# A change to a kernel

A Trainium2 kernel in raw Bass. Each change is traced through the code before it is run; then its result is given, and at the end why.

## The inputs

From the reference program:

~~~python
D_MODEL = 1024
BATCH = 1
SEQ = 1024
DEPTH = 1
PLE_DIM = 256
EPS = 1e-6
N_HEADS = 8
QK_NOPE = 64
QK_ROPE = 32
QK_HEAD = QK_NOPE + QK_ROPE
V_HEAD = 64
Q_LORA = 256
KV_LORA = 128
ROPE_THETA = 10000.0
Q_BLOCK = 128
ATTN_WIDTH = N_HEADS * V_HEAD
POOL_WINDOWS = (2, 4, 8, 16)
POOL_GROUPS = 4
POOL_WIDTH = 512
POOL_GROUP_DIM = POOL_WIDTH // POOL_GROUPS
N_EXPERTS = 32
TOP_K = 4
D_EXPERT = 1024
SWIGLU_ALPHA = 1.702
SWIGLU_LIMIT = 7.0
EXPERT_BLOCK = 128
IN_SPLITS = (Q_LORA, Q_LORA + KV_LORA, Q_LORA + KV_LORA + QK_ROPE,
             Q_LORA + KV_LORA + QK_ROPE + POOL_WIDTH)
IN_PROJ_WIDTH = Q_LORA + KV_LORA + QK_ROPE + POOL_WIDTH + 2 * D_MODEL
kernel_name = "hybrid_mla_pool_moe_ple_block"
~~~

The reference program's inputs, by name, type and shape:

~~~text
x: float32 [1, 1024, 1024]
p: float32 [1, 1, 1024, 256]
positions: int32 [1, 1024]
g_mix: float32 [1, 1024]
w_in: float32 [1, 1024, 2976]
g_q_lat: float32 [1, 256]
w_q_b: float32 [1, 256, 768]
g_kv_lat: float32 [1, 128]
w_kv_b: float32 [1, 128, 1024]
g_q_head: float32 [1, 96]
g_k_nope: float32 [1, 64]
g_k_rope: float32 [1, 32]
w_pool: float32 [1, 4, 128, 128]
pool_scale: float32 [1, 512]
w_attn_out: float32 [1, 512, 1024]
w_pool_out: float32 [1, 512, 1024]
w_o: float32 [1, 1024, 1024]
g_ffn: float32 [1, 1024]
w_router: float32 [1, 1024, 32]
b_router: float32 [1, 32]
w_gate_up: float32 [1, 32, 1024, 2048]
b_gate_up: float32 [1, 32, 2048]
w_down: float32 [1, 32, 1024, 1024]
b_down: float32 [1, 32, 1024]
g_ple: float32 [1, 1024]
w_ple_gate: float32 [1, 1024, 1024]
w_ple: float32 [1, 256, 1024]
~~~

## The kernel

This version passes the check below. Parts that the changes do not touch are left out, as marked.

~~~python
from contextlib import ExitStack
import numpy as np
import concourse.bass as bass
from concourse import mybir
ALU = mybir.AluOpType
ACT = mybir.ActivationFunctionType
AX = mybir.AxisListType
F32 = mybir.dt.float32
BF16 = mybir.dt.bfloat16
I32 = mybir.dt.int32
U32 = mybir.dt.uint32
P = 128
# ... lines 13 to 16 left out
TOP_K = 4
POOL_WINDOWS = (2, 4, 8, 16)
NEG = -1e30
BANK = 512
# ... lines 21 to 24 left out
def two_stage_loop(eng, tiles, lead, follow):
    lead(0, 0)
    with eng.Fori(0, tiles // 2 - 1) as i:
        for b in (0, 1):
            lead(2 * i + (b + 1), 1 - b)
            follow(2 * i + b, b)
    lead(tiles - 1, 1)
    follow(tiles - 2, 0)
    follow(tiles - 1, 1)
# ... lines 34 to 62 left out
def pair_loop(eng, tiles, body, first=0):
# ... lines 64 to 66 left out
def view(arena, start, *dims):
    flat = arena[:, start:start + int(np.prod(dims))]
    if len(dims) == 1:
        return flat
    names = "abc"[:len(dims)]
    return flat.rearrange(
        f"p ({' '.join(names)}) -> p {' '.join(names)}", **{n: d for n, d in zip(names, dims)})
def build(nc, x, p, positions, g_mix, w_in, g_q_lat, w_q_b, g_kv_lat, w_kv_b, g_q_head, g_k_nope,
          g_k_rope, w_pool, pool_scale, w_attn_out, w_pool_out, w_o, g_ffn, w_router, b_router,
          w_gate_up, b_gate_up, w_down, b_down, g_ple, w_ple_gate, w_ple, out):
    S, D = x.shape[1:]
    T = S // P
    K = D // P
    QL, KL = g_q_lat.shape[1], g_kv_lat.shape[1]
    HD = g_q_head.shape[1]
    NOPE, ROPE = g_k_nope.shape[1], g_k_rope.shape[1]
    HALF = ROPE // 2
    H = w_q_b.shape[2] // HD
    V = w_kv_b.shape[2] // H - NOPE
    LAT = QL + KL + ROPE
    G, C = w_pool.shape[1:3]
    POOL = G * C
    GATE_A = LAT + POOL
    GATE_P = GATE_A + D
    E = w_router.shape[2]
    FF = w_down.shape[2]
    KF = FF // P
    PLE = p.shape[3]
    KP = PLE // P
# ... lines 96 to 101 left out
    w_in, w_q_b, w_kv_b, w_attn_out, w_pool_out, w_o = (
        a[0] for a in (w_in, w_q_b, w_kv_b, w_attn_out, w_pool_out, w_o))
    w_gate_up, w_down, w_ple_gate, w_ple, p2d = w_gate_up[0], w_down[0], w_ple_gate[0], w_ple[0], p[0, 0]
# ... lines 105 to 109 left out
    with ExitStack() as top:
        def sb(name, shape, dt=F32, ctx=top):
            return ctx.enter_context(nc.sbuf_tensor(name, shape, dt))
        arena_w = sb("arena_w", [P, 3 * 8192])
        arena_h = sb("arena_h", [P, 8192])
        arena_m = sb("arena_m", [P, 8192])
        arena_a = sb("arena_a", [P, 8192])
        ident = sb("ident", [P, P])
        gain_row = sb("gain_row", [P, D])
        eps = sb("eps", [P, 1])
# ... lines 120 to 123 left out
        bias_gu = sb("bias_gu", [P, E * 2 * KF])
        bias_dn = sb("bias_dn", [P, E * K])
        banks = [top.enter_context(nc.psum_tensor(f"bank{i}", [P, BANK], F32)) for i in range(8)]
        always = top.enter_context(nc.semaphore("always"))
        def wait_value(eng, sem, value):
            if not isinstance(value, int):
                value = eng.to_reg(value)
                eng.wait_ge(always, 1)
            eng.wait_ge(sem, value)
        hT = view(arena_h, 0, K, S)
        mT = view(arena_m, 0, K, S)
        attnT = view(arena_a, 0, KA, S)
        mixedT = view(arena_a, KA * S, KO, S)
        q_full = view(arena_w, 0, T, H, HD)
# ... lines 138 to 143 stand in the diff
            def sem(n):
# ... lines 145 to 158 stand in the diff
                q_tmp = [view(arena_m, 2048 + 768 * b, H, HD) for b in (0, 1)]
                k_tmp = [view(arena_m, 3584 + 512 * b, H, NOPE) for b in (0, 1)]
# ... lines 161 to 178 left out
                cc = view(arena_m, 7168, T, ROPE)
                sn = view(arena_m, 7168 + T * ROPE, T, ROPE)
                pos_i = stat.bitcast(I32)[:, 80:88]
                pos_f = stat[:, 90:98]
                inv = stat[:, 100:116]
                ang, turns, red = (view(arena_m, 2048 + 128 * j, T, HALF) for j in range(3))
                ang_c, turns_c = (view(arena_m, 2048 + 128 * j, T, HALF) for j in (3, 4))
# ... lines 186 to 192 stand in the diff
                n_bias = (E * 2 * KF + E * K) // P
# ... lines 194 to 205 stand in the diff
                                sp.dma_start(xt[b], x2d[bass.ds(i * (2 * P) + b * P, P), :]).then_inc(sem(f"x{b}"), 16)
                    @block.gpsimd
                    def _(pool):
                        pool.memset(eps[:, :], EPS).then_inc(always, 1)
                        pool.memset(ident[:, :], 0.0).then_inc(sem("pc"), 1)
                        pool.iota(iota_e[:, :], pattern=[[1, E]], base=0, channel_multiplier=0,
                                  allow_small_or_imprecise_dtypes=True).then_inc(sem("pc"), 1)
                        for j in range(HALF):
                            f = float(np.float32(ROPE_THETA) ** np.float32(-2 * j / ROPE))
                            pool.memset(inv[:, j:j + 1], f).then_inc(sem("pc"), 1)
# ... lines 216 to 222 stand in the diff
                        pool.dma_start(g_kn, g_k_nope[0].partition_broadcast(P)).then_inc(sem("g_small"), 16)
                        pool.dma_start(g_kr, g_k_rope[0].partition_broadcast(P)).then_inc(sem("g_small"), 16)
                        pool.dma_start(b_rows[:, 0:4, :], b_gate_up[0].rearrange("e (f c) -> (e f) c", c=P)
                                       .rearrange("(j r) c -> r j c", r=P)).then_inc(sem("biases"), 16)
                        pool.dma_start(b_rows[:, 4:6, :], b_down[0].rearrange("e (f c) -> (e f) c", c=P)
                                       .rearrange("(j r) c -> r j c", r=P)).then_inc(sem("biases"), 16)
                        pool.wait_ge(sem("g_small"), 80)
                        pool.wait_ge(sem("angles"), 4)
                        pool.wait_ge(always, 1)
                        pool.sem_inc(sem("rotated"), 2)
                        def rotate(n, b):
# ... lines 234 to 255 left out
                            pool.tensor_tensor(krb[:, 0:HALF], krn[b][:, HALF:ROPE], s_1[:, 0:HALF], ALU.mult).then_inc(sem("pk"), 1)
                            pool.tensor_tensor(krb[:, HALF:ROPE], krn[b][:, 0:HALF], s_1[:, HALF:ROPE], ALU.mult).then_inc(sem("pk"), 1)
# ... lines 258 to 260 left out
                            pool.tensor_copy(k_full[:, bass.ds(n, 1), :, NOPE:HD].rearrange("p o h d -> p (o h) d"),
                                             krr.unsqueeze(1).broadcast_to([P, H, ROPE])).then_inc(sem("rotated"), 1)
# ... lines 263 to 276 stand in the diff
                                t = pe.transpose((TP0, TP1)[k // 4][:, (k % 4) * P:(k % 4 + 1) * P],
# ... lines 278 to 283 stand in the diff
                        def heads(n, b):
# ... lines 285 to 298 left out
                            m.then_inc(sem("q_psum"), 1)
# ... lines 300 to 321 stand in the diff
                            act.activation(hT[:, 0:4, bass.ds(n * P, P)], TP0[:, :].rearrange("p (k t) -> p k t", t=P), ACT.Copy).then_inc(sem("hT_act"), 1)
# ... lines 323 to 329 left out
                        def heads(n, b):
                            wait_value(act, sem("q_psum"), n + 1)
                            for j, bank in enumerate((Q0, Q1)):
                                act.activation(sq_q[:, 4 * j:4 * j + 4, :].rearrange("p h d -> p (h d)"), bank[:, 0:H * HD // 2],
                                               ACT.Square, scale=float(HD) ** -0.5).then_inc(sem("sq"), 1)
                            wait_value(act, sem("kv_psum"), n + 1)
                            for j, bank in enumerate((KV0, KV1)):
                                kv = bank[:, :].rearrange("p (h d) -> p h d", d=NOPE + V)
                                act.activation(sq_k[:, 4 * j:4 * j + 4, :], kv[:, :, 0:NOPE],
                                               ACT.Square, scale=float(NOPE) ** -0.5).then_inc(sem("sq"), 1)
                            for j, bank in enumerate((KV0, KV1)):
                                kv = bank[:, :].rearrange("p (h d) -> p h d", d=NOPE + V)
                                act.activation(v_full[:, bass.ds(n, 1), 4 * j:4 * j + 4, :].rearrange("p o h d -> p (o h) d"),
# ... lines 343 to 353 stand in the diff
                        c3 = float(np.float32(two_pi - c1 - c2))
                        magic = 1.5 * 2.0 ** 23
                        pi_in = float(np.nextafter(np.float32(np.pi), np.float32(0)))
                        dve.wait_ge(sem("pos"), 16)
                        dve.wait_ge(sem("pc"), 2 + HALF)
                        dve.wait_ge(always, 1)
                        dve.tensor_copy(pos_f, pos_i).then_inc(sem("v"), 1)
# ... lines 361 to 382 left out
                        dve.tensor_scalar(red, ang_c, pi_in, -pi_in, ALU.min, ALU.max).then_inc(sem("reduced"), 1)
                        dve.tensor_scalar(ang, ang, pi_in, -pi_in, ALU.min, ALU.max).then_inc(sem("reduced"), 1)
                        def scale(n, b):
                            wait_value(dve, sem("rms"), n + 1)
# ... lines 387 to 395 stand in the diff
                            wait_value(dve, sem("xT_psum"), n + 1)
# ... lines 397 to 402 stand in the diff
                            wait_value(dve, sem("v_rs3"), n + 1)
                            dve.tensor_scalar(latn[b][:, 0:QL], BL[b][:, 0:QL], rs3[:, 0:1], None, ALU.mult)
                            dve.scalar_tensor_tensor(krn[b], BL[b][:, QL + KL:LAT], rs3[:, 2:3], g_kr, ALU.mult, ALU.mult)
                            dve.tensor_scalar(latn[b][:, QL:QL + KL], BL[b][:, QL:QL + KL], rs3[:, 1:2], None, ALU.mult).then_inc(sem("latn"), 1)
# ... lines 407 to 409 left out
                        def heads(n, b):
# ... lines 411 to 422 left out
                            for j, bank in enumerate((KV0, KV1)):
                                kv = bank[:, :].rearrange("p (h d) -> p h d", d=NOPE + V)
                                m = dve.tensor_tensor(k_tmp[b][:, 4 * j:4 * j + 4, :], kv[:, :, 0:NOPE],
                                                      rsh[:, H + 4 * j:H + 4 * j + 4].unsqueeze(2).broadcast_to([P, 4, NOPE]), ALU.mult)
# ... lines 427 to 437 stand in the diff
                pads = [view(arena_w, spare_w + j * (S + PAD), S + PAD) for j in range(3)]
                pooled = [view(arena_m, 5120 + 1024 * b, S) for b in (0, 1)]
                uT, sums = pads[0], pads[1:]
# ... lines 441 to 470 stand in the diff
                            if g >= 2:
# ... lines 472 to 477 left out
                    def _(act):
                        def scaled(g):
# ... lines 480 to 482 left out
                            for h in range(2):
# ... lines 484 to 491 stand in the diff
                                               ACT.Copy).then_inc(sem("u_kept"), 1)
# ... lines 493 to 519 left out
        def attend():
            ctx, sem = stage("att")
            with ctx:
# ... lines 523 to 536 left out
                SCALE = float(1.0 / np.sqrt(HD))
# ... lines 538 to 541 left out
                with nc.Block() as block:
# ... lines 543 to 571 left out
                    def _(pe):
# ... lines 573 to 596 left out
                        def values(h, b, s):
                            wait_value(pe, sem("probT_kept"), kept(h, s))
                            for t in range(s + 1):
                                m = pe.matmul(obank[s // 4][b * V:(b + 1) * V, (s % 4) * P:(s % 4 + 1) * P], vst[b][:, t, :],
                                              probT[s % 2][:, t, :], start=(t == 0), stop=(t == s))
                            if s % 4 == 3:
                                m.then_inc(sem("o_psum"), 1)
# ... lines 604 to 638 left out
                    def _(act):
# ... lines 640 to 643 left out
                        def exps(h, s):
# ... lines 645 to 648 left out
                            if two:
                                act.activation(prob[s % 2][:, 0:BANK], pair[0][:, :], ACT.Exp, bias=negmax[s % 2], scale=SCALE,
                                               accum_out=total[s % 2])
                                act.activation(prob[s % 2][:, BANK:(s + 1) * P], pair[1][:, 0:(s - 3) * P], ACT.Exp, bias=negmax[s % 2],
                                               scale=SCALE, accum_out=total2[s % 2]).then_inc(sem("exps"), 1)
# ... lines 654 to 730 left out
        def merge():
            ctx, sem = stage("merge")
            with ctx:
                WB = 8192
# ... lines 735 to 738 left out
                sig = [[view(arena_w, WB + 6144 + 512 * (2 * n + j), BANK) for j in (0, 1)] for n in (0, 1)]
                prod = [[view(arena_w, WB + 8192 + 512 * (2 * n + j), BANK) for j in (0, 1)] for n in (0, 1)]
                with nc.Block() as block:
                    @block.sync
                    def _(sp):
# ... lines 744 to 747 left out
                        def load(c, b):
                            s = sem(f"w{b}")
                            sp.dma_start(wga[b], w_in[:, columns(GATE_A, c)].rearrange("(k p) n -> p k n", p=P)).then_inc(s, 16)
                            sp.dma_start(wgp[b], w_in[:, columns(GATE_P, c)].rearrange("(k p) n -> p k n", p=P)).then_inc(s, 16)
                            sp.dma_start(wya[b], w_attn_out[:, columns(0, c)].rearrange("(k p) n -> p k n", p=P)).then_inc(s, 16)
                            sp.dma_start(wyp[b], w_pool_out[:, columns(0, c)].rearrange("(k p) n -> p k n", p=P)).then_inc(s, 16)
# ... lines 754 to 789 left out
                                    act.activation(sig[n][j], banks[4 * n + j][:, :], ACT.Sigmoid).then_inc(sem("sig"), 1)
# ... lines 791 to 800 left out
                                wait_value(dve, sem("sig"), 4 * c + (2 * n + 2))
# ... lines 802 to 818 left out
        def route():
            ctx, sem = stage("route")
            with ctx:
                w_out = view(arena_w, 0, K, D)
                xt = [view(arena_a, D * b, D) for b in (0, 1)]
                x1 = [view(arena_a, D * (2 + b), D) for b in (0, 1)]
                h2 = [view(arena_a, D * (4 + b), D) for b in (0, 1)]
                junk = view(arena_a, D * 6, D)
# ... lines 827 to 846 left out
                expo = view(arena_h, 5696, T, TOP_K)
                esum, ersum = view(arena_h, 5728, T), view(arena_h, 5736, T)
# ... lines 849 to 857 stand in the diff
                earlier = sb("r_earlier", [P, P], BF16, ctx=ctx)
# ... lines 859 to 861 left out
                with nc.Block() as block:
# ... lines 863 to 926 left out
                    def _(pe):
                        def project(n, b):
                            wait_value(pe, sem("fetched"), n + 1)
                            for j in (0, 1):
                                for k in range(K):
                                    m = pe.matmul(banks[2 * b + j][:, :], mts[b][:, k, :], w_out[:, k, j * BANK:(j + 1) * BANK],
                                                  start=(k == 0), stop=(k == K - 1))
                            m.then_inc(sem("x1_psum"), 1)
                        def router(n, b):
                            wait_value(pe, sem("h2_ready"), n + 1)
                            for k in range(K):
                                m = pe.transpose((TB0, TB1)[k // 4][:, (k % 4) * P:(k % 4 + 1) * P], h2[b][:, k * P:(k + 1) * P], ident[:, :])
                            m.then_inc(sem("h2T_psum"), 1)
                            wait_value(pe, sem("h2T"), 2 * n + 2)
                            for k in range(K):
                                m = pe.matmul(LG[:, 0:E], h2T[b][:, k, :], w_r[:, k, :], start=(k == 0), stop=(k == K - 1))
                            m.then_inc(sem("logits"), 1)
# ... lines 944 to 952 stand in the diff
                            wait_value(act, sem("x1_sum"), n + 1)
                            act.activation(junk, x1[b], ACT.Square, scale=float(D) ** -0.5, accum_out=ms).then_inc(sem("ms"), 1)
                            wait_value(act, sem("ms"), n + 1)
                            act.activation(rms, ms, ACT.Sqrt, bias=eps[:, :]).then_inc(sem("rms"), 1)
# ... lines 957 to 963 stand in the diff
                    def _(dve):
# ... lines 965 to 973 left out
                        def norm(n, b):
                            wait_value(dve, sem("x1_psum"), n + 1)
                            wait_value(dve, sem(f"x{b}"), 8 * n + (16 - 8 * b))
                            wait_value(dve, sem("rows_free"), n + 1)
                            for j in (0, 1):
                                half = slice(j * BANK, (j + 1) * BANK)
                                m = dve.tensor_tensor(x1[b][:, half], banks[2 * b + j][:, :], xt[b][:, half], ALU.add)
                            m.then_inc(sem("x1_sum"), 1)
                            wait_value(dve, sem("rms"), n + 1)
                            dve.reciprocal(rstd, rms).then_inc(sem("rstd"), 1)
                            wait_value(dve, sem("rstd"), n + 1)
                            dve.scalar_tensor_tensor(h2[b], x1[b], rstd, gain_row[:, :], ALU.mult, ALU.mult).then_inc(sem("h2_ready"), 1)
# ... lines 986 to 1052 left out
                        then(dve.tensor_tensor(oh_all, iota_e[:, :].unsqueeze(1).broadcast_to([P, T * TOP_K, E]),
                                               e_all.rearrange("p t k -> p (t k)").unsqueeze(2).broadcast_to([P, T * TOP_K, E]), ALU.is_equal))
                        then(dve.tensor_tensor(oh_all, oh_all, shift_e.unsqueeze(1).broadcast_to([P, T * TOP_K, E]), ALU.mult))
# ... lines 1056 to 1069 stand in the diff
                xg2 = view(arena_a, D, D)[0:TURN, :]
                y_a = view(arena_a, 2 * D, D)
# ... lines 1072 to 1084 left out
                def n_items(eng):
                    return field(eng, 0, 3, E, E + S * TOP_K // WIDTH)
# ... lines 1087 to 1108 stand in the diff
                        sp.wait_ge(sem("ple"), 48)
                    @block.gpsimd
                    def _(pool):
                        def gather(i):
                            slot = field(pool, i, 1, 0, SLOTS - WIDTH)
                            pool.dma_start(idx_a, list_dram[bass.ds(slot, P), :]).then_inc(sem("idx"), 16)
                            pool.dma_start(idx_b, list_dram[bass.ds(slot + P, REST), :]).then_inc(sem("idx"), 16)
# ... lines 1116 to 1125 left out
                    def _(pe):
# ... lines 1127 to 1143 left out
                        def item(i, width):
                            wait_value(pe, sem("xT_act"), 2 * i + 2)
                            wait_value(pe, sem("xT_dve"), 2 * i + 2)
# ... lines 1147 to 1153 stand in the diff
                                    for k in range(K):
                                        m = pe.matmul(GU[f % 3][:, to:to + width], w[c][:, k, at:at + P], xT[:, k, 0:width],
                                                      start=(k == 0), stop=(k == K - 1), skip_group_check=True)
                                m.then_inc(sem("gu_psum"), 1)
                            pe.reg_mov(width_ahead, field(pe, i + 1, 2, 0, WIDTH))
                            turn_x(i + 1)
                            wait_value(pe, sem("act"), KF * i + KF)
# ... lines 1161 to 1167 stand in the diff
                                    wait_value(pe, sem("xT_act"), 2 * i + 4)
# ... lines 1169 to 1173 left out
                                m.then_inc(sem("dn_psum"), 1)
# ... lines 1175 to 1177 left out
                        def turn_y(i, d, rest):
# ... lines 1179 to 1181 left out
                            at = slice((d % 4) * P, (d % 4 + 1) * P)
# ... lines 1183 to 1203 left out
                    def _(act):
# ... lines 1205 to 1211 left out
                        with act.Fori(0, n) as i:
# ... lines 1213 to 1216 left out
                            for half in (0, 1):
                                wait_value(act, sem("y_psum"), K * i + 4 * (half + 1))
                                at = slice(half * BANK, (half + 1) * BANK)
# ... lines 1220 to 1250 left out
                                wait_value(dve, sem("gu_psum"), KF * i + (f + 1))
# ... lines 1252 to 1260 left out
                                wait_value(dve, sem("dn_psum"), K * i + (d + 1))
# ... lines 1262 to 1266 left out
        def combine():
            ctx, sem = stage("comb")
            with ctx:
                w_gate = view(arena_h, 0, K, D)
                w_emb = view(arena_m, 4096, KP, D)
# ... lines 1272 to 1280 stand in the diff
                TB0, TB1, TP = banks[0:3]
                gate_bank, emb_bank = banks[4:6], banks[6:8]
                with nc.Block() as block:
# ... lines 1284 to 1289 stand in the diff
                            wait_value(sp, sem("out"), n + 1)
                            sp.dma_start(out2d[bass.ds(n * P, P), :], outt[b]).then_inc(sem("stored"), 16)
# ... lines 1292 to 1319 left out
                    def _(dve):
                        def norm(n, b):
                            wait_value(dve, sem(f"x{b}"), 16 * n + (32 - 16 * b))
                            wait_value(dve, sem(f"y{b}"), 32 * n + (64 - 32 * b))
                            for j in range(TOP_K):
                                last = j == TOP_K - 1
                                dve.scalar_tensor_tensor(x2[b], yg[b][j], gts[b][:, j:j + 1], x1[b] if j == 0 else x2[b],
                                                         ALU.mult, ALU.add).then_inc(sem("summed" if last else "part"), 1)
                                if last:
                                    wait_value(dve, sem("summed"), n + 1)
                                else:
                                    wait_value(dve, sem("part"), 3 * n + (j + 1))
                            wait_value(dve, sem("rms"), n + 1)
                            dve.reciprocal(rstd, rms).then_inc(sem("rstd"), 1)
                            wait_value(dve, sem("rstd"), n + 1)
                            dve.scalar_tensor_tensor(xn[b], x2[b], rstd, gain_row[:, :], ALU.mult, ALU.mult).then_inc(sem("xn"), 1)
                        def keep(n, b):
                            wait_value(dve, sem("xnT_psum"), n + 1)
                            dve.tensor_copy(xnT[b][:, 4:8, :].rearrange("p k t -> p (k t)"), TB1[:, :]).then_inc(sem("xnT"), 1)
                        def finish(n, b):
                            wait_value(dve, sem("sig"), 2 * n + 2)
# ... lines 1341 to 1353 left out
                    def _(act):
                        def norm(n, b):
                            wait_value(act, sem("summed"), n + 1)
                            act.activation(junk, x2[b], ACT.Square, scale=float(D) ** -0.5, accum_out=ms).then_inc(sem("ms"), 1)
                            wait_value(act, sem("ms"), n + 1)
                            act.activation(rms, ms, ACT.Sqrt, bias=eps[:, :]).then_inc(sem("rms"), 1)
                        def keep(n, b):
                            wait_value(act, sem("xnT_psum"), n + 1)
                            act.activation(xnT[b][:, 0:4, :].rearrange("p k t -> p (k t)"), TB0[:, :], ACT.Copy).then_inc(sem("xnT"), 1)
                            act.activation(pT[b].rearrange("p k t -> p (k t)"), TP[:, 0:KP * P], ACT.Copy).then_inc(sem("xnT"), 1)
# ... lines 1364 to 1368 left out
                                act.activation(sig[:, j * BANK:(j + 1) * BANK], gate_bank[j][:, :], ACT.Sigmoid).then_inc(sem("sig"), 1)
# ... lines 1370 to 1376 left out
                            wait_value(pe, sem("xn"), n + 1)
# ... lines 1378 to 1386 left out
                                wait_value(pe, sem("sig"), 2 * n)
# ... lines 1388 to 1411 left out
def kernel(**inputs):
# ... lines 1413 to 1416 left out
    for name in INS:
        a = np.ascontiguousarray(inputs[name])
        arrays[f"in_{name}_dram"] = a
        args.append(nc.dram_tensor(f"in_{name}_dram", a.shape, mybir.dt.from_np(a.dtype), kind="ExternalInput").ap())
    shape = inputs["x"].shape
    args.append(nc.dram_tensor("out_0_dram", shape, F32, kind="ExternalOutput").ap())
# ... lines 1423 to 1425 left out
~~~

## The check

Each version is built for the chip and then run in the instruction-level simulator with its race detector on. The run must end, and the outputs must be finite and agree with the reference within bounds. A version can fail by a data race, a semaphore race, a deadlock, NaN or inf, wrong values, a read of memory that it has not written, or a refusal by the build. The simulator fills memory that was never written with NaN and refuses most reads of bytes that still belong to an earlier tile. The race detector takes semaphore waits and drains, with what follows from them, as order. Queue order serves between TensorE's matmuls and transposes, except in the row-tile case below; on another engine it does not order a compute instruction's write after an earlier compute instruction's read, whatever the distance. It also counts as data races, when nothing orders them, two engines on one PSUM bank and 32-partition quadrant, reads included; two matmuls from different row tiles of one tiling mode into one bank and quadrant; and two Pool instructions in which different Q7 cores both read or both write the same 16 partitions, the cores being counted from each operand's start partition. A wait on an engine's compute instruction covers its earlier compute instructions. Most reads of SBUF or PSUM bytes last written under another tensor's name are refused, padding included.

## Change 1, to the kernel above

~~~diff
--- before.py
+++ after.py
@@ -138,6 +138,7 @@
         k_full = view(arena_w, T * H * HD, T, H, HD)
         v_full = view(arena_w, 2 * T * H * HD, T, H, V)
         spare_w = 2 * T * H * HD + T * H * V
+        front_sems = []
         def stage(name):
             ctx = ExitStack()
             sems = {}
@@ -145,14 +146,23 @@
                 if n not in sems:
                     sems[n] = ctx.enter_context(nc.semaphore(f"{name}_{n}"))
                 return sems[n]
+            if name == "front":
+                front_sems.append(sems)
             return ctx, sem
+        w_u_late = view(arena_m, 0, K, POOL - 2 * C)
+        w_u = ([view(arena_a, D * (6 + g), K, C) for g in (0, 1)] + [w_u_late[:, :, g * C:(g + 1) * C] for g in range(G - 2)])
+        def pool_channels(pe, g):
+            for h in range(2):
+                for k in range(K):
+                    m = pe.matmul(banks[4 * (g % 2) + h][:, :], w_u[g][:, k, :],
+                                  hT[:, k, h * BANK:(h + 1) * BANK], start=(k == 0), stop=(k == K - 1))
+            return m
         def front():
             ctx, sem = stage("front")
             with ctx:
-                xt = [view(arena_a, D * (5 + b), D) for b in (0, 1)]
-                junk = view(arena_a, 0, D)
-                xn = [view(arena_a, D * (1 + b), D) for b in (0, 1)]
-                hts = [view(arena_a, D * (3 + b), K, P) for b in (0, 1)]
+                xt = [view(arena_a, D * b, D) for b in (0, 1)]
+                xn = [view(arena_a, D * (2 + b), D) for b in (0, 1)]
+                hts = [view(arena_a, D * (4 + b), K, P) for b in (0, 1)]
                 latn = [view(arena_m, 400 * b, QL + KL) for b in (0, 1)]
                 krn = [view(arena_m, 800 + 32 * b, ROPE) for b in (0, 1)]
                 latT = [view(arena_m, 1024 + 512 * b, 3, P) for b in (0, 1)]
@@ -186,7 +196,9 @@
                 w_lat = view(arena_w, spare_w, K, LAT)
                 w_q = view(arena_w, spare_w + K * LAT, 2, H * HD)
                 w_kv = view(arena_w, spare_w + K * LAT + 2 * H * HD, H * (NOPE + V))
-                b_rows = view(arena_h, 0, 6, P)
+                behind = spare_w + K * LAT + 2 * H * HD + H * (NOPE + V)
+                b_rows = view(arena_w, behind, 6, P)
+                junk = view(arena_w, behind + 6 * P, D // 2).bitcast(BF16)
                 TP0, TP1, BL0, BL1, Q0, Q1, KV0, KV1 = banks
                 BL = (BL0, BL1)
                 BT = TP0
@@ -194,12 +206,15 @@
                 with nc.Block() as block:
                     @block.sync
                     def _(sp):
+                        sp.dma_start(pos_i, positions[0].rearrange("(t p) -> p t", p=P), allow_slow_non_contiguous=True).then_inc(sem("pos"), 16)
                         sp.dma_start(xt[0], x2d[0:P, :]).then_inc(sem("x0"), 16)
                         sp.dma_start(xt[1], x2d[P:2 * P, :]).then_inc(sem("x1"), 16)
                         sp.dma_start(gain_row[:, :], g_mix[0].partition_broadcast(P)).then_inc(sem("gain"), 16)
                         sp.dma_start(w_lat, w_in[:, 0:LAT].rearrange("(k p) n -> p k n", p=P)).then_inc(sem("w_lat"), 16)
                         sp.dma_start(w_q, w_q_b.rearrange("(k p) n -> p k n", p=P)).then_inc(sem("w_q"), 16)
                         sp.dma_start(w_kv, w_kv_b).then_inc(sem("w_kv"), 16)
+                        for g in (0, 1):
+                            sp.dma_start(w_u[g], w_in[:, LAT + g * C:LAT + (g + 1) * C].rearrange("(k p) n -> p k n", p=P)).then_inc(sem("w_u"), 16)
                         with sp.Fori(1, T // 2) as i:
                             for b in (0, 1):
                                 wait_value(sp, sem("xn_ready"), 2 * i + (b - 1))
@@ -216,7 +231,6 @@
                         pool.wait_ge(sem("pc"), 1)
                         pool.affine_select(out=ident[:, :], in_=ident[:, :], compare_op=ALU.not_equal, fill=1.0,
                                            base=0, pattern=[[-1, P]], channel_multiplier=1).then_inc(sem("ident"), 1)
-                        pool.dma_start(pos_i, positions[0].rearrange("(t p) -> p t", p=P), allow_slow_non_contiguous=True).then_inc(sem("pos"), 16)
                         pool.dma_start(g_lat3[:, 0:2], g_q_lat[0].rearrange("(k p) -> p k", p=P), allow_slow_non_contiguous=True).then_inc(sem("g_small"), 16)
                         pool.dma_start(g_lat3[:, 2:3], g_kv_lat[0].rearrange("(k p) -> p k", p=P), allow_slow_non_contiguous=True).then_inc(sem("g_small"), 16)
                         pool.dma_start(g_qh, g_q_head[0].partition_broadcast(P)).then_inc(sem("g_small"), 16)
@@ -263,14 +277,6 @@
                         pair_loop(pool, T, rotate)
                     @block.tensor
                     def _(pe):
-                        pe.wait_ge(sem("ident"), 1)
-                        pe.wait_ge(sem("biases"), 32)
-                        for j in range(n_bias):
-                            t = pe.transpose(banks[4 + j // 4][:, (j % 4) * P:(j % 4 + 1) * P], b_rows[:, j, :], ident[:, :])
-                        t.then_inc(sem("bias_psum"), 1)
-                        pe.wait_ge(sem("bias_read"), 2)
-                        pe.wait_ge(sem("w_q"), 16)
-                        pe.wait_ge(sem("w_kv"), 16)
                         def latents(n, b):
                             wait_value(pe, sem("xn_ready"), n + 1)
                             for k in range(K):
@@ -278,6 +284,10 @@
                                                  xn[b][:, k * P:(k + 1) * P], ident[:, :])
                             t.then_inc(sem("xT_psum"), 1)
                             wait_value(pe, sem("hts_ready"), 2 * n + 2)
+                            if isinstance(n, int) and n == 0:
+                                pe.wait_ge(sem("w_lat"), 16)
+                                pe.wait_ge(sem("w_q"), 16)
+                                pe.wait_ge(sem("w_kv"), 16)
                             for k in range(K):
                                 m = pe.matmul(BL[b][:, 0:LAT], hts[b][:, k, :], w_lat[:, k, :], start=(k == 0), stop=(k == K - 1))
                             m.then_inc(sem("lat_psum"), 1)
@@ -300,22 +310,29 @@
                             for j, bank in enumerate((KV0, KV1)):
                                 m = pe.matmul(bank[:, :], latT[b][:, 2, :], w_kv[:, j * BANK:(j + 1) * BANK], start=True, stop=True)
                             m.then_inc(sem("kv_psum"), 1)
-                        pe.wait_ge(sem("w_lat"), 16)
+                        pe.wait_ge(sem("ident"), 1)
                         four_part_loop(pe, T, nothing, latents, nothing, heads)
+                        pe.wait_ge(sem("w_u"), 32)
+                        pool_channels(pe, 0)
+                        pe.wait_ge(sem("biases"), 32)
+                        for j in range(n_bias):
+                            t = pe.transpose(BL[j // 4][:, (j % 4) * P:(j % 4 + 1) * P], b_rows[:, j, :], ident[:, :])
+                        t.then_inc(sem("bias_psum"), 1)
                     @block.scalar
                     def _(act):
-                        act.wait_ge(sem("bias_psum"), 1)
-                        act.activation(bias_gu[:, :], banks[4][:, :], ACT.Copy).then_inc(sem("bias_read"), 1)
-                        act.wait_ge(sem("reduced"), 2)
-                        act.activation(cc[:, :, 0:HALF], red, ACT.Sin).then_inc(sem("angles"), 1)
-                        act.activation(cc[:, :, HALF:ROPE], red, ACT.Sin).then_inc(sem("angles"), 1)
-                        act.activation(sn[:, :, 0:HALF], ang, ACT.Sin, scale=-1.0).then_inc(sem("angles"), 1)
-                        act.activation(sn[:, :, HALF:ROPE], ang, ACT.Sin).then_inc(sem("angles"), 1)
+                        def tables():
+                            act.wait_ge(sem("reduced"), 2)
+                            act.activation(cc[:, :, 0:HALF], red, ACT.Sin).then_inc(sem("angles"), 1)
+                            act.activation(cc[:, :, HALF:ROPE], red, ACT.Sin).then_inc(sem("angles"), 1)
+                            act.activation(sn[:, :, 0:HALF], ang, ACT.Sin, scale=-1.0).then_inc(sem("angles"), 1)
+                            act.activation(sn[:, :, HALF:ROPE], ang, ACT.Sin).then_inc(sem("angles"), 1)
                         def scale(n, b):
                             wait_value(act, sem(f"x{b}"), 8 * n + (16 - 8 * b))
                             act.activation(junk, xt[b], ACT.Square, scale=float(D) ** -0.5, accum_out=ms[b]).then_inc(sem("a_ms"), 1)
                             wait_value(act, sem("a_ms"), n + 1)
                             act.activation(rms[b], ms[b], ACT.Sqrt, bias=eps[:, :]).then_inc(sem("rms"), 1)
+                            if isinstance(n, int) and n == 1:
+                                tables()
                         def turn(n, b):
                             wait_value(act, sem("xT_psum"), n + 1)
                             act.activation(hts[b][:, 0:4, :].rearrange("p k t -> p (k t)"), TP0[:, :], ACT.Copy).then_inc(sem("hts_ready"), 1)
@@ -343,11 +360,12 @@
                                                kv[:, :, NOPE:NOPE + V], ACT.Copy)
                             wait_value(act, sem("msh"), 2 * n + 2)
                             act.activation(rmsh, msh, ACT.Sqrt, bias=eps[:, :]).then_inc(sem("rmsh"), 1)
+                        act.wait_ge(always, 1)
                         four_part_loop(act, T, scale, turn, latent, heads)
+                        act.wait_ge(sem("bias_psum"), 1)
+                        act.activation(bias_gu[:, :], BL0[:, :], ACT.Copy)
                     @block.vector
                     def _(dve):
-                        dve.wait_ge(sem("bias_psum"), 1)
-                        dve.tensor_copy(bias_dn[:, :], banks[5][:, 0:E * K]).then_inc(sem("bias_read"), 1)
                         two_pi = 2.0 * np.pi
                         c1 = 6.28125
                         c2 = float(np.float32(np.round((two_pi - c1) * 2.0 ** 20) / 2.0 ** 20))
@@ -387,9 +405,6 @@
                             dve.reciprocal(rstd[b], rms[b]).then_inc(sem("v_rstd"), 1)
                             if isinstance(n, int) and n == 0:
                                 dve.wait_ge(sem("gain"), 16)
-                                dve.wait_ge(sem("angles"), 4)
-                                dve.wait_ge(sem("g_small"), 80)
-                                dve.wait_ge(sem("bias_psum"), 1)
                             wait_value(dve, sem("v_rstd"), n + 1)
                             dve.scalar_tensor_tensor(xn[b], xt[b], rstd[b], gain_row[:, :], ALU.mult, ALU.mult).then_inc(sem("xn_ready"), 1)
                         def turn(n, b):
@@ -397,6 +412,9 @@
                             dve.tensor_copy(hts[b][:, 4:8, :].rearrange("p k t -> p (k t)"), TP1[:, :]).then_inc(sem("hts_ready"), 1)
                             dve.tensor_copy(hT[:, 4:8, bass.ds(n * P, P)], TP1[:, :].rearrange("p (k t) -> p k t", t=P))
                         def latent(n, b):
+                            if isinstance(n, int) and n == 0:
+                                dve.wait_ge(sem("angles"), 4)
+                                dve.wait_ge(sem("g_small"), 80)
                             wait_value(dve, sem("rms3"), n + 1)
                             dve.reciprocal(rs3, rms3).then_inc(sem("v_rs3"), 1)
                             wait_value(dve, sem("rotated"), n + 1)
@@ -427,11 +445,12 @@
                                 if j:
                                     m.then_inc(sem("k_tmp"), 1)
                         four_part_loop(dve, T, scale, turn, latent, heads)
+                        dve.wait_ge(sem("bias_psum"), 1)
+                        dve.tensor_copy(bias_dn[:, :], BL1[:, 0:E * K])
         def pool_branch():
             ctx, sem = stage("pool")
             PAD = POOL_WINDOWS[-1]
             with ctx:
-                w_u = view(arena_m, 0, K, POOL)
                 w_mix = view(arena_m, 4096, G, C)
                 scale_c = view(arena_m, 4608, G)
                 inv_n = view(arena_m, 4640, PAD)
@@ -441,30 +460,26 @@
                 with nc.Block() as block:
                     @block.sync
                     def _(sp):
-                        sp.dma_start(w_u, w_in[:, LAT:LAT + POOL].rearrange("(k p) n -> p k n", p=P)).then_inc(sem("w_u"), 16)
+                        sp.dma_start(w_u_late, w_in[:, LAT + 2 * C:LAT + POOL].rearrange("(k p) n -> p k n", p=P)).then_inc(sem("w_u"), 16)
                         sp.dma_start(w_mix, w_pool.rearrange("o g c d -> c (o g) d")).then_inc(sem("w_mix"), 16)
                         sp.dma_start(scale_c, pool_scale[0].rearrange("(g c) -> c g", c=C), allow_slow_non_contiguous=True).then_inc(sem("w_mix"), 16)
                     @block.gpsimd
                     def _(pool):
+                        for s in front_sems[0].values():
+                            pool.sem_clear(s)
                         for j in range(3):
                             pool.memset(pads[j][:, 0:PAD], 0.0).then_inc(sem("consts"), 1)
                         for j in range(PAD):
                             pool.memset(inv_n[:, j:j + 1], 1.0 / (j + 1)).then_inc(sem("consts"), 1)
                     @block.tensor
                     def _(pe):
-                        pe.wait_ge(sem("w_u"), 16)
-                        def channels(g):
-                            for h in range(2):
-                                for k in range(K):
-                                    m = pe.matmul(banks[4 * (g % 2) + h][:, :], w_u[:, k, g * C:(g + 1) * C],
-                                                  hT[:, k, h * BANK:(h + 1) * BANK], start=(k == 0), stop=(k == K - 1))
-                            m.then_inc(sem("u_psum"), 1)
-                        channels(0)
                         for g in range(G):
                             if g + 1 < G:
                                 if g >= 1:
                                     pe.wait_ge(sem("u_kept"), 2 * g)
-                                channels(g + 1)
+                                if g == 1:
+                                    pe.wait_ge(sem("w_u"), 16)
+                                pool_channels(pe, g + 1).then_inc(sem("u_psum"), 1)
                             if g == 0:
                                 pe.wait_ge(sem("w_mix"), 32)
                             pe.wait_ge(sem("pooled"), g + 1)
@@ -484,8 +499,8 @@
                                 act.activation(mixedT[:, g, h * BANK:(h + 1) * BANK], banks[4 * (g % 2) + 2 + h][:, :], ACT.Copy,
                                                scale=scale_c[:, g:g + 1]).then_inc(sem("mixed"), 1)
                         for g in range(G):
-                            act.wait_ge(sem("u_psum"), g + 1)
                             if g:
+                                act.wait_ge(sem("u_psum"), g)
                                 act.wait_ge(sem("pooled"), g)
                             for h in range(2):
                                 act.activation(uT[:, PAD + h * BANK:PAD + (h + 1) * BANK], banks[4 * (g % 2) + h][:, :],
@@ -849,9 +864,9 @@
                 c_0, c_a, c_b = (view(arena_h, 5760 + 2 * E * j, 2, E) for j in range(3))
                 nit, cnt = c_0[:, 0, :], c_0[:, 1, :]
                 eid, before, chunk, count, lo, cap, row = (view(arena_h, 6000 + j, 1) for j in range(7))
-                le, tmp, oh, first, shift_e = (view(arena_h, 6112 + E * j, E) for j in range(5))
-                slot_all, e_all, row_all = (view(arena_h, 6272 + T * TOP_K * j, T, TOP_K) for j in range(3))
-                oh_all = view(arena_h, 6400, T * TOP_K, E)
+                le, tmp, oh, first, shift_e = (view(arena_a, 7424 + E * j, E) for j in range(5))
+                slot_all, e_all, row_all = (view(arena_a, 7168 + T * TOP_K * j, T, TOP_K) for j in range(3))
+                oh_all = view(arena_h, 6144, T * TOP_K, E)
                 fields = view(arena_h, 6016, ITEM_FIELDS)
                 fields_i = view(arena_h, 6024, ITEM_FIELDS).bitcast(I32)
                 start_e = view(arena_h, 6048, E)
@@ -944,9 +959,16 @@
                             wait_value(pe, sem("chosen"), n + 1)
                             pe.matmul(RK[:, 0:E], earlier[:, :], chosen[:, :], start=True, stop=True)
                             pe.matmul(RK[:, E:2 * E], ones[:, :], chosen[:, :], start=True, stop=True).then_inc(sem("ranks"), 1)
+                        project(0, 0)
                         pe.wait_ge(sem("w_r"), 32)
                         pe.wait_ge(sem("consts"), 4)
-                        two_stage_loop(pe, T, project, router)
+                        with pe.Fori(0, T // 2 - 1) as i:
+                            for b in (0, 1):
+                                project(2 * i + (b + 1), 1 - b)
+                                router(2 * i + b, b)
+                        project(T - 1, 1)
+                        router(T - 2, 0)
+                        router(T - 1, 1)
                     @block.scalar
                     def _(act):
                         def norm(n, b):
@@ -957,7 +979,20 @@
                         def keep(n, b):
                             wait_value(act, sem("h2T_psum"), n + 1)
                             act.activation(h2T[b][:, 0:4, :].rearrange("p k t -> p (k t)"), TB0[:, :], ACT.Copy).then_inc(sem("h2T"), 1)
-                        two_stage_loop(act, T, norm, keep)
+                        norm(0, 0)
+                        for c in (2, 3):
+                            load_gate_up(act, 0, c)
+                        for c in range(D // CW):
+                            load_down(act, 0, c)
+                        with act.Fori(0, T // 2 - 1) as i:
+                            for b in (0, 1):
+                                norm(2 * i + (b + 1), 1 - b)
+                                keep(2 * i + b, b)
+                        norm(T - 1, 1)
+                        for c in (0, 1):
+                            load_gate_up(act, 0, c)
+                        keep(T - 2, 0)
+                        keep(T - 1, 1)
                         act.wait_ge(sem("shifted"), 1)
                         act.activation(expo, expo, ACT.Exp).then_inc(sem("expo"), 1)
                     @block.vector
@@ -1056,14 +1091,21 @@
                         then(dve.tensor_reduce(row_all.rearrange("p t k -> p (t k)"), oh_all, AX.X, ALU.add))
                         then(dve.tensor_tensor(row_all, row_all, slot_all, ALU.add))
                         dve.tensor_copy(dest_all[:, :, :], row_all)
+        CW = 2 * P
+        CH = FF // CW
+        wg = [view(arena_w, 2 * K * CW * c, K, CW) for c in range(CH)]
+        wu = [view(arena_w, 2 * K * CW * c + K * CW, K, CW) for c in range(CH)]
+        wd = [view(arena_w, 2 * K * FF + KF * CW * c, KF, CW) for c in range(D // CW)]
+        w_gu_here = [top.enter_context(nc.semaphore(f"w_gu{c}")) for c in range(CH)]
+        w_dn_here = [top.enter_context(nc.semaphore(f"w_dn{c}")) for c in range(D // CW)]
+        def load_gate_up(eng, e, c):
+            for w, at in ((wg, c * CW), (wu, FF + c * CW)):
+                eng.dma_start(w[c], w_gate_up[bass.ds(e, 1)][:, :, at:at + CW].rearrange("o (k p) n -> p (o k) n", p=P)).then_inc(w_gu_here[c], 16)
+        def load_down(eng, e, c):
+            eng.dma_start(wd[c], w_down[bass.ds(e, 1)][:, :, c * CW:(c + 1) * CW].rearrange("o (k p) n -> p (o k) n", p=P)).then_inc(w_dn_here[c], 16)
         def experts():
             ctx, sem = stage("ex")
             with ctx:
-                CW = 2 * P
-                CH = FF // CW
-                wg = [view(arena_w, 2 * K * CW * c, K, CW) for c in range(CH)]
-                wu = [view(arena_w, 2 * K * CW * c + K * CW, K, CW) for c in range(CH)]
-                wd = [view(arena_w, 2 * K * FF + KF * CW * c, KF, CW) for c in range(D // CW)]
                 REST = WIDTH - P
                 xg = view(arena_a, 0, D)
                 TURN = 96
@@ -1087,22 +1129,16 @@
                 with nc.Block() as block:
                     @block.sync
                     def _(sp):
-                        def load(i, first):
+                        def load(i):
                             e = field(sp, i, 0, 0, E - 1)
-                            up, dn = w_gate_up[bass.ds(e, 1)], w_down[bass.ds(e, 1)]
                             for c in range(CH):
-                                if not first:
-                                    wait_value(sp, sem("gu_psum"), KF * i + (2 * c + 2 - KF))
-                                for w, at in ((wg, c * CW), (wu, FF + c * CW)):
-                                    sp.dma_start(w[c], up[:, :, at:at + CW].rearrange("o (k p) n -> p (o k) n", p=P)).then_inc(sem(f"w_gu{c}"), 16)
+                                wait_value(sp, sem("gu_psum"), KF * i + (2 * c + 2 - KF))
+                                load_gate_up(sp, e, c)
                             for c in range(D // CW):
-                                if not first:
-                                    wait_value(sp, sem("dn_psum"), K * i + (2 * c + 2 - K))
-                                sp.dma_start(wd[c], dn[:, :, c * CW:(c + 1) * CW].rearrange("o (k p) n -> p (o k) n", p=P)).then_inc(sem(f"w_dn{c}"), 16)
-                        n = n_items(sp)
-                        load(0, True)
-                        with sp.Fori(1, n) as i:
-                            load(i, False)
+                                wait_value(sp, sem("dn_psum"), K * i + (2 * c + 2 - K))
+                                load_down(sp, e, c)
+                        with sp.Fori(1, n_items(sp)) as i:
+                            load(i)
                         sp.dma_start(view(arena_h, 0, K, D), w_ple_gate.rearrange("(k p) n -> p k n", p=P)).then_inc(sem("ple"), 16)
                         sp.dma_start(view(arena_m, 4096, KP, D), w_ple.rearrange("(k p) n -> p k n", p=P)).then_inc(sem("ple"), 16)
                         sp.dma_start(gain_row[:, :], g_ple[0].partition_broadcast(P)).then_inc(sem("ple"), 16)
@@ -1147,7 +1183,7 @@
                             for f in range(KF):
                                 c, at = f // 2, (f % 2) * P
                                 if f % 2 == 0:
-                                    wait_value(pe, sem(f"w_gu{c}"), 32 * i + 32)
+                                    wait_value(pe, w_gu_here[c], 32 * i + 32)
                                 if f >= 3:
                                     wait_value(pe, sem("gu_read"), KF * i + (f - 2))
                                 for w, to in ((wg, 0), (wu, WIDTH)):
@@ -1161,7 +1197,7 @@
                             for d in range(K):
                                 c, at = d // 2, (d % 2) * P
                                 if d % 2 == 0:
-                                    wait_value(pe, sem(f"w_dn{c}"), 16 * i + 16)
+                                    wait_value(pe, w_dn_here[c], 16 * i + 16)
                                 if d == 0:
                                     wait_value(pe, sem("xT_dve"), 2 * i + 3)
                                 elif d == 1:
@@ -1272,9 +1308,9 @@
                 yg = [[view(arena_w, D * (4 * b + j), D) for j in range(TOP_K)] for b in (0, 1)]
                 x1, x2, xn, outt = ([view(arena_w, D * (8 + 2 * j + b), D) for b in (0, 1)] for j in range(4))
                 xnT = [view(arena_w, D * (16 + b), K, P) for b in (0, 1)]
-                pt = [view(arena_w, D * 18 + PLE * b, PLE) for b in (0, 1)]
-                pT = [view(arena_w, D * 18 + PLE * (2 + b), KP, P) for b in (0, 1)]
-                sig, junk = view(arena_w, D * 19, D), view(arena_w, D * 20, D)
+                pt = [view(arena_m, 6144 + PLE * b, PLE) for b in (0, 1)]
+                pT = [view(arena_m, 6144 + PLE * (2 + b), KP, P) for b in (0, 1)]
+                sig, junk = view(arena_w, D * 20, D), view(arena_m, 0, D)
                 dst = [view(arena_w, D * 21 + 4 * b, TOP_K).bitcast(I32) for b in (0, 1)]
                 gts = [view(arena_w, D * 21 + 8 + 4 * b, TOP_K) for b in (0, 1)]
                 ms, rms, rstd = (view(arena_w, D * 21 + 16 + j, 1) for j in range(3))
@@ -1284,6 +1320,8 @@
                     @block.sync
                     def _(sp):
                         for b in (0, 1):
+                            if b:
+                                sp.wait_ge(sem("y0"), 64)
                             sp.dma_start(x1[b], x1_dram[b * P:(b + 1) * P, :]).then_inc(sem(f"x{b}"), 16)
                             sp.dma_start(pt[b], p2d[b * P:(b + 1) * P, :]).then_inc(sem(f"x{b}"), 16)
                         def store(n, b):
~~~

### Trace

1. Hunks in order.
 - Front: `front_sems`; `pool_channels` and `w_u` hoisted; `xt`, `xn`, `hts` moved within arena_a.
 - `b_rows` and a BF16 `junk` at `behind` in arena_w.
 - `pos_i` load moved to SP; two `w_u` loads added on SP.
 - Bias transposes moved from banks 4 and 5 at the start to BL0 and BL1 at the end.
 - Weight waits moved into `latents(0)`, the Sin tables into `scale(1)`, the angles and g_small waits into `latent(0)`.
 - Pool branch: `w_u_late`, `sem_clear` of the front semaphores, shifted `u_psum` counts.
 - Route: scratch moved; `project(0, 0)` ahead of the `w_r` wait; expert 0 weights loaded from ACT.
 - Experts: loaders and `w_gu_here`, `w_dn_here` at top level.
 - Combine: `pt`, `pT`, `sig`, `junk` moved; an SP wait on `y0`.

2. Front space. spare_w = 2·6144 + 4096 = 16384. w_lat takes 3328, w_q 1536, w_kv 1024, so behind = 22272. b_rows is 768, to 23040; junk is 512 fp32 words, to 23552, below 24576. The bitcast gives 1024 BF16 elements for a 1024-wide Square, and `accum_out=ms[b]` stays fp32. arena_a holds xt 0..2048, xn 2048..4096, hts 4096..6144, w_u[0] 6144..7168, w_u[1] 7168..8192. These do not overlap.

3. Can mixedT destroy early w_u? mixedT starts at 4096; group 2 lies at 6144 and group 3 at 7168. Group 2 is written by ACT after the mix matmul of g=2, which PE issues after channels(1), the last reader of w_u[1]. The Trainium skill's TensorE page says matmuls complete in program order, so those reads precede.

4. Removed waits in front. ACT lost `bias_psum`, which led back to the Pool memsets; `act.wait_ge(always, 1)` now covers eps. PE still waits `ident`. w_lat, w_q and w_kv are waited in `latents(0)`, before any `heads`. DVE waits `gain` in scale(0); g_kr and g_lat3 are first needed in `latent` or later, behind `g_small` 80. DVE latT work follows `latn`, hence the same wait.

5. Could the Sin tables deadlock or be overwritten? ACT needs `reduced` 2, which DVE produces before its loop. DVE blocks in latent(0) on `rotated`, which Pool raises only after its own wait on `angles` 4, which needs ACT to reach scale(1). The body of four_part_loop is left out; the passing SP loads both xt[0] and xt[1] ahead and starts its loop at tile 2, consistent with scale(1) in the prologue. ang and its relatives (2048..2688) overlap q_tmp[0], written in heads(0); DVE passes `rotated` in latent(0) first, which Pool raises only after its wait on `angles`, so the reads are done.

6. PSUM at the end of front. pool_channels(0) writes banks 0 and 1, that is TP0 and TP1. Their last readers are the hts and hT copies and the latT copies of tile 7. DVE's hT copy has no increment, yet precedes `latn` on DVE, and a wait on an engine's compute instruction covers its earlier compute instructions; heads(7) depends on it. The ACT hT copy is covered likewise by the later rms3 chain. Bias transposes j=0..3 fill BL0's 512 columns, j=4,5 fill 256 of BL1. Old BL readers end at `latn`. ACT reads BL0 and DVE reads BL1 after `bias_psum`, in different banks, with PE done. hT is complete by the same chain.

7. Pool counts. channels(1), (2), (3) raise u_psum to 1, 2, 3. ACT at g=0 waits nothing: bank 0 and 1 data precede `bias_psum`, waited in the earlier Block. At g=1,2,3 it waits 1,2,3, which match. PE at g=1 waits u_kept 2 before reusing banks 0 and 1, and `w_u` 16 before the late half. w_u_late is arena_m 0..2048, clear of w_mix at 4096 and pooled at 5120.

8. Does `pool.sem_clear(s)` race with pool-branch semaphores? The front stage's context has exited, so the numbers may have been returned. If a number were handed out again at once, the clear could meet SP's w_u increment. Nothing printed shows the allocator's order or whether an exit clears. The passing code closes each stage with no printed clear and starts the next stage's counts from zero, which fits either numbers not reused at once, or a clear on exit. In the first case, the clear comes after the front Block and before any reuse. It remains a risk, not a finding.

9. Route scratch. oh_all is 32·32 = 1024 words, 6144..7168, inside the old run of le through oh_all (6112..7424). The moved items take arena_a 7168..7264 and 7424..7584, above route junk (6144..7168). Lines 827 to 846 are left out, so other users there cannot be excluded.

10. Prefetch from ACT. c=2,3 fill arena_w 8192..16384, wd fills 16384..24576, and w_out holds 0..8192. c=0,1 are issued after norm(7), which waited x1_sum 8, itself after x1_psum 8, the last matmul's increment. So w_out is read out before it is overwritten. `n_items` has lower bound E, one item at least per expert, so item 0 being expert 0 is consistent. Each w_gu_here gets 2·16 = 32 and each w_dn_here 16; PE waits 32·i+32 and 16·i+16. SP's load(1) waits gu_psum 2 at c=0, after PE passed 32, so old and new increments are ordered, and CH = 4 covers every chunk.

11. project(0, 0) before `w_r` and `consts`. It reads mts behind `fetched`, and w_out. The w_out load line is left out; merge's WB = 8192 leaves 0..8192 free, consistent with an earlier load. Its add on DVE uses xt, not router weights. The remaining project and router sequence equals two_stage_loop.

12. Combine. w_emb ends at 6144; pt is 6144..6656, pT 6656..7168; junk is arena_m 0..1024; sig is 20480..21504, below dst at 21504. `y0` gains four gathers of 16 for tile 0, so 64 is reachable if the Pool gathers do not need tile 1's x1, and DVE's count for tile 0 is the same 64. Later y0 increments reuse yg[0] only after tile 0 is consumed, hence above 64.

13. Weighing. The traced buffers, counts and banks close. The riskiest new accesses are ACT's load over w_out, closed by `wait_value(act, sem("x1_sum"), n + 1)`, and the semaphore clears, which no printed line shows to collide. The version is expected to pass; a semaphore race from those clears is the main alternative.

Verdict before the run: it passes the check (chance of passing: 72 in 100).

### Result

The version passed the check.

## Why change 1 passed

A near version failed with a data race:

~~~text
RaceCondition: Single-core race (core 0)
READ(eps) without proper synchronization with prior op WRITE(eps) which is Pool instruction #5, but this READ is only synchronized with Pool instructions through #4.
Prior Instruction I-92 :  PL Memset out=[dt.float32@eps_set:[[1, 128], [1, 1]]] mode=Const constant=897988541  update:S[always]++1
Current Instruction I-487 : ACT Activation wait:S[front_a_ms]>=1 out=[dt.float32@arena_m_set+6962:[[8192, 128], [1, 1]]] in=[dt.float32@arena_m_set+6960:[[8192, 128], [1, 1]], dt.float32@eps_set:[[1, 128], [1, 1]], 1, 0] func=ActivationFunctionType.Sqrt  update:S[front_rms]++1
~~~

From that version to this one:

~~~diff
--- before.py
+++ after.py
@@ -361,4 +361,5 @@
                             wait_value(act, sem("msh"), 2 * n + 2)
                             act.activation(rmsh, msh, ACT.Sqrt, bias=eps[:, :]).then_inc(sem("rmsh"), 1)
+                        act.wait_ge(always, 1)
                         four_part_loop(act, T, scale, turn, latent, heads)
                         act.wait_ge(sem("bias_psum"), 1)
~~~

The easiest place to break was ACT's first read of `eps`. Pool writes it with `pool.memset(eps[:, :], EPS).then_inc(always, 1)`, and `scale(0)` reads it as `bias=eps[:, :]`. The old kernel opened ACT's front program with `act.wait_ge(sem("bias_psum"), 1)`. PE raised that only after `ident`, a later Pool instruction than the memset, so the memset was covered. The change moves that wait behind the loop. It adds `act.wait_ge(always, 1)` ahead of `four_part_loop`, which orders the memset directly.

The near version differs by that one line. Its message pairs the write I-92, Pool instruction #5, `update:S[always]++1`, with the read I-487, the Sqrt with `wait:S[front_a_ms]>=1`. Only Pool instructions through #4 were ordered before it. In `scale(0)` the waits are on the x0 load and on ACT's own `a_ms`; neither leads back to the memset. The helper `wait_value` waits `always` only for values that are not plain ints, so the call with n = 0 got no cover from it.

The deciding rule is in the message: the read needs a wait that reaches the write. The semaphore, `always`, stands both in the message and in the code.

The trace in hindsight. The forecast was right. Step 4 decided it: it noted that ACT lost `bias_psum`, which led back to the Pool memsets, and that `act.wait_ge(always, 1)` covers eps. Step 13 named other accesses as riskiest, though the near version broke on step 4's line.

Steps resting on left-out lines or a guess: 3 (the value of `KA` and ACT's wait on the mix matmul), 4 (the order inside `four_part_loop` and the latT work), 5 (the shape of `four_part_loop`), 6 (the latT copies and the waits in PE's `heads`), 8 (semaphore reuse), 9 (other scratch users), 10 (item 0 being expert 0), 11 (the `w_out` load), 12 (what the Pool gathers wait for). The pass settles these doubts for the simulator: no semaphore race from `sem_clear`, no scratch clash and no deadlock on `y0`. It settles nothing about the chip.

To carry over. When a change moves or removes an engine's opening wait, list every constant that the wait covered through a chain, such as `eps` here, and find the wait that now orders its first read, in the calls with plain int indices too.
